# A change to a kernel

A Trainium2 kernel in raw Bass. Each change is traced through the code before it is run; then its result is given, and at the end why.

## The inputs

From the reference program:

~~~python
D_MODEL = 1024
BATCH = 1
SEQ = 512
DEPTH = 1
PLE_DIM = 256
MIX_WIDTH = D_MODEL
ATTN_WIDTH = MIX_WIDTH // 2
SGU_WIDTH = MIX_WIDTH - ATTN_WIDTH
HEAD_DIM = 64
N_ATTN_HEADS = ATTN_WIDTH // HEAD_DIM
N_SGU_GROUPS = 4
SGU_GROUP_DIM = SGU_WIDTH // N_SGU_GROUPS
SGU_CHUNK = 128
DILATION_PAIRS = ((128, 1), (512, 4), (2048, 16))
QBLK = 128
D_FF = ((8 * D_MODEL + 3 * 256 - 1) // (3 * 256)) * 256
PROJ_COLS = 3 * ATTN_WIDTH + 2 * SGU_WIDTH
EPS = 1e-6
NEG = -1e30
DEPTH_2 = 2
N_MIXERS = 2
N_A_LAYERS = (DEPTH_2 + 1) // 2
N_B_LAYERS = DEPTH_2 // 2
Q_BLOCK = 128
SB_HEADS = 16
SB_HEAD_DIM = D_MODEL // SB_HEADS
DSA_HEADS = 16
DSA_LATENT = 128
DSA_V_DIM = D_MODEL // DSA_HEADS
IDX_HEADS = 8
IDX_DIM = 64
TOPK_MAX = 256
DSA_IN = DSA_HEADS * DSA_LATENT + DSA_LATENT + IDX_HEADS * IDX_DIM + IDX_DIM + IDX_HEADS
NUM_BUCKETS = 32
MAX_DISTANCE = 128
FFN_DIM = 2816
CONV_W = 3
RMS_EPS = 1e-6
NEG_2 = -1e30
_drawn_inputs = setup_inputs
def setup_inputs(seed=0):
    out = dict(first_inputs(seed))
    for name, value in second_inputs(seed + 1).items():
        if name != "x":
            out[name + "_2"] = value
    return out
def setup_inputs(seed=0):
    import zlib
    import numpy as np
    out = dict(_drawn_inputs(seed))
    spreads = {}
    factors = {'sgu_ln_g': 3.478,
     'sgu_ln_b': 6.822,
     'b_pe_gate': 8.0,
     'ada_b_2': 6.372,
     'norm_mix_2': 6.356,
     'norm_ffn_2': 4.896,
     'dsa_q_norm_2': 8.0,
     'dsa_k_norm_2': 8.0,
     'rel_bias_2': 5.067,
     'ffn_conv_b_2': 8.0}
    for name, (base, spread) in spreads.items():
        noise = np.random.default_rng([zlib.crc32(name.encode()), seed]).standard_normal(out[name].shape)
        drawn = base * np.exp(spread * noise) if base else spread * noise
        out[name] = __import__('jax').numpy.asarray(drawn.astype(out[name].dtype))
    for name, factor in factors.items():
        out[name] = (out[name] * factor).astype(out[name].dtype)
    return out
~~~

## The kernel

This version passes the check below. Parts that the changes do not touch are left out, as marked.

~~~python
from contextlib import ExitStack
import math
import numpy as np
import concourse.bass as bass
from concourse import mybir
F32 = mybir.dt.float32
F32R = mybir.dt.float32r
BF16 = mybir.dt.bfloat16
U32 = mybir.dt.uint32
ACT = mybir.ActivationFunctionType
ALU = mybir.AluOpType
P = 128
S = 512
D = 1024
DC = D // P
TT = S // P
# ... lines 17 to 23 left out
D_HEADS, D_LAT, D_V = 16, 128, 64
IDX_HEADS, IDX_DIM = 8, 64
# ... lines 26 to 37 left out
PHASES = [("z", 4), ("u", 4), ("q", 4), ("k", 4), ("v", 4), ("out1", 8), ("gu1", 2 * FC), ("down1", FC),
          ("pe_proj", 2), ("pe_gate", 8),
          ("bq", 8), ("bk", 8), ("bv", 8), ("out2", 8), ("gu2", 2 * FC), ("down2", FC),
          ("qi", 4), ("ki", 1), ("lat", 1), ("dq", 16), ("uv", 1), ("out3", 8), ("gu3", 2 * FC), ("down3", FC)]
# ... lines 42 to 47 left out
TILES = [("z", "act", 4), ("u", "act", 4), ("q", "act", 4), ("k", "act", 4), ("v", "act", 4), ("out1", "act", 8),
         ("gu1", "dve", 44), ("pe_proj", "act", 8), ("pe_gate", "act", 8), ("bq", "act", 8), ("bk", "act", 8),
         ("bv", "act", 8), ("out2", "x", 8), ("gu2", "dve", 44), ("qi", "act", 4), ("ki", "act", 1),
         ("lat", "act", 1), ("dq", "act", 16), ("uv", "act", 8), ("out3", "x", 8), ("gu3", "dve", 44)]
# ... lines 52 to 56 left out
SPLITS = [("pre_mix", 8), ("sgu", 4), ("attn", 4), ("pre_ffn", 8), ("down1", FC), ("p", 2), ("pe_gate", 8), ("mix0", 8),
          ("battn", 8), ("ffn0", 8), ("down2", FC), ("mix1", 8), ("dattn", 8), ("ffn1", 8), ("down3", FC)]
# ... lines 59 to 62 left out
POOL_LOWS = ["pre_mix", "pre_ffn", "mix0", "ffn0", "mix1", "ffn1"]
# ... lines 64 to 68 left out
NORM_GROUPS = {"pre_mix": (8,), "sgu": (4,), "attn": (3, 1), "post_mix": (7, 1), "pre_ffn": (2, 2, 2, 1, 1),
               "post_ffn": (2, 2, 2, 1, 1), "mix0": (7, 1), "ffn0": (7, 1), "mix1": (2, 2, 2, 1, 1), "ffn1": (7, 1)}
# ... lines 71 to 77 left out
    before = 0
# ... lines 79 to 83 left out
T_AT = {"pre_mix": 0, "sgu": 8, "attn": 12, "pre_ffn": 16, "mix0": 24, "ffn0": 32, "mix1": 40, "ffn1": 48}
VECS = [("ln_pre_mix", 8), ("attn_out_norm", 4), ("sgu_out_norm", 4), ("ln_post_mix", 8), ("ln_pre_ffn", 8),
        ("ln_post_ffn", 8), ("b_pe_gate", 8), ("norm_mix_2", 16), ("norm_ffn_2", 16), ("ada_b_2", 2 * MOD),
        ("dsa_q_norm_2", 1), ("dsa_k_norm_2", 1), ("conv", 2 * FC * 8)]
VEC, _n = {}, 0
for _name, _count in VECS:
    VEC[_name] = _n
# ... lines 91 to 97 stand in the diff
        return (stack or ctx).enter_context(nc.sbuf_tensor(name, shape, dt))
    def sem(name):
        return ctx.enter_context(nc.semaphore(name))
    with ctx:
        x = sb("x", [P, DC, S])
        a_hi = sb("a_hi", [P, DC, S], F32R)
        a_lo = sb("a_lo", [P, DC, S], F32R)
# ... lines 105 to 107 left out
        big = sb("big", [P, 24, S])
        tmp = sb("tmp", [P, 4, S])
        y = sb("y", [P, DC, S])
        bias = sb("bias", [P, DC, S])
        squares = sb("squares", [P, 2, S])
        square_sum = sb("square_sum", [P, 2, S])
        diag = sb("diag", [P, TT, P])
        rms = sb("rms", [P, 5, TT])
# ... lines 116 to 123 left out
        kq_gain = sb("kq_gain", [P, 1])
        ada_part = sb("ada_part", [P, ADA_STEP])
        n_stat = 2 * D_HEADS * TT
        neg_max = sb("neg_max", [P, n_stat])
        den = sb("den", [P, n_stat])
        rden = sb("rden", [P, n_stat])
# ... lines 130 to 138 stand in the diff
            sgu_g = sb("sgu_g", [P, P], F32, first)
            sgu_b = sb("sgu_b", [P, P], F32, first)
            bs = sb("bs", [P, GROUPS, P], F32, first)
            ws = sb("ws", [P, GROUPS, P], F32, first)
        with ExitStack() as second:
            probs_t = sb("probs_t", [P, 4, S], F32, second)
# ... lines 145 to 147 left out
        with ExitStack() as second:
            k_lat = sb("k_lat", [P, S], F32, second)
            not_selected = sb("not_selected", [P, TT, S], BF16, second)
            lat_hi = sb("lat_hi", [P, S], F32R, second)
            lat_lo = sb("lat_lo", [P, S], F32R, second)
            ctx.push(second.pop_all())
        bank = [ctx.enter_context(nc.psum_tensor(f"bank{i}", [P, S], F32)) for i in range(8)]
        rstd_bank = bank[5]
        ident = consts[:, 0, :]
# ... lines 157 to 162 left out
        q_rms = squares[:, 0, 0:5 * D_HEADS * TT].rearrange("p (k n) -> p k n", k=5)
# ... lines 164 to 167 left out
        def f32(ap):
            return ap.bitcast(F32)
        raw_landed = [sem(f"raw_landed{j}") for j in range(RAW)]
        zeroed = sem("zeroed")
        split_begun = sem("split_begun")
        high_ready = sem("high_ready")
        split_ready = sem("split_ready")
        block_done = sem("block_done")
        banks_free = {"act": sem("banks_free_act"), "dve": sem("banks_free_dve")}
        down_done = sem("down_done")
# ... lines 178 to 184 stand in the diff
        rms_ready, inverse_step, diag_ready, rstd_ready = sem("rms_ready"), sem("inverse_step"), sem("diag_ready"), sem("rstd_ready")
        scaled_ready, hi_ready, lo_ready, lo_pool_ready = sem("scaled_ready"), sem("hi_ready"), sem("lo_ready"), sem("lo_pool_ready")
        x_ready = sem("x_ready")
        z_step, z_std, z_normed = sem("z_step"), sem("z_std"), sem("z_normed")
        ws_masked = sem("ws_masked")
        mixed_ready, mixed_step, sgu_ready = sem("mixed_ready"), sem("mixed_step"), sem("sgu_ready")
        post_step = sem("post_step")
        silu_ready, conv_base, conv_step, hidden_ready = sem("silu_ready"), sem("conv_base"), sem("conv_step"), sem("hidden_ready")
        cond_ready, ada_done, ada_copied, mods_ready = sem("cond_ready"), sem("ada_done"), sem("ada_copied"), sem("mods_ready")
        ada_landed = [sem(f"ada_landed{j}") for j in range(4)]
        pe_ready, gate_ready, gate_step = sem("pe_ready"), sem("gate_ready"), sem("gate_step")
# ... lines 196 to 202 stand in the diff
        lat_split, uv_ready, selected, top_step = sem("lat_split"), sem("uv_ready"), sem("selected"), sem("top_step")
        def freed(name, n):
            eng, before = FREED[name]
            if eng == "x":
                return x_ready, X_AT[name] + n
            return banks_free[eng], 4 + before[eng] + n
        def low_done(name, c):
            if name not in POOL_LOWS:
                return lo_ready, LOW_AT[name] + c + 1
            return (lo_pool_ready, POOL_AT[name] + c // 2 + 1) if c % 2 else (lo_ready, LOW_AT[name] + c // 2 + 1)
        def pe_begin(pe, name):
            before = FREED[name][1]
            pe.wait_ge(banks_free["act"], 4 + before["act"])
            pe.wait_ge(banks_free["dve"], 4 + before["dve"])
        def pe_three_passes(pe, o, lhs_hi, lhs_lo, rhs_hi, rhs_lo, start, stop, **kw):
            pe.matmul(o, lhs_hi, rhs_hi, start=start, stop=False, **kw)
            pe.matmul(o, lhs_hi, rhs_lo, start=False, stop=False, **kw)
            return pe.matmul(o, lhs_lo, rhs_hi, start=False, stop=stop, **kw)
        def pe_tile(pe, name, j, i, first_bank=0, norm=None):
            s = (START[name] + j) % SPLIT
            pe.wait_ge(split_ready, START[name] + 1 + i)
            counter, value = freed(name, i - 3)
            pe.wait_ge(counter, value)
            for k in range(DC):
                if norm and k == DC - 2:
                    pe_sum_group(pe, norm, 0)
                m = pe_three_passes(pe, bank[(j + first_bank) % 4][:], w_hi[:, s, k * P:(k + 1) * P], w_lo[:, s, k * P:(k + 1) * P],
                                    a_hi[:, k, :], a_lo[:, k, :], k == 0, k == DC - 1)
            m.then_inc(block_done, 1)
        def pe_tile_pair(pe, name, j, chunks, high, low, start=True, stop=True):
# ... lines 233 to 236 left out
            for k in chunks:
                cols = slice(k * P, (k + 1) * P)
                pe.wait_ge(*high(k))
                for o, s in tiles:
                    pe.matmul(o[:], w_hi[:, s, cols], a_hi[:, k, :], start=start and k == chunks[0], stop=False, skip_group_check=True)
                    pe.matmul(o[:], w_lo[:, s, cols], a_hi[:, k, :], start=False, stop=False, skip_group_check=True)
                pe.wait_ge(*low(k))
                for o, s in tiles:
                    last = stop and k == chunks[-1]
                    m = pe.matmul(o[:], w_hi[:, s, cols], a_lo[:, k, :], start=False, stop=last, skip_group_check=True)
                    if last:
                        m.then_inc(block_done, 1)
        def pe_tiles(pe, name, split=None, norm=None):
            n = COUNT[name]
            pe_begin(pe, name)
            done = 0
            if split == "attn":
                for j in (0, 2):
                    pe_tile_pair(pe, name, j, range(4, 8), lambda k: (hi_ready, SPLIT_AT["sgu"] + k - 3), lambda k: low_done("sgu", k - 4), stop=False)
                    if j == 0:
                        pe_spread(pe, "attn")
                for j in (0, 2):
                    pe_tile_pair(pe, name, j, range(4), lambda k: (hi_ready, SPLIT_AT["attn"] + k + 1), lambda k: low_done("attn", k), start=False)
                done = 4
            elif split is not None:
                pe_tile_pair(pe, name, 0, range(DC), lambda k: (hi_ready, SPLIT_AT[split] + k + 1), lambda k: low_done(split, k))
                for j in range(2, 4):
                    pe_tile(pe, name, j, j)
# ... lines 265 to 272 left out
        def pe_token_tiles(pe, name, halves=1):
            pe_begin(pe, name)
            for h in range(halves):
                for b in range(4):
# ... lines 277 to 279 left out
                    for t in range(TT):
                        if h and b == 0:
                            pe.wait_ge(*freed(name, t + 1))
                        for k2 in range(2):
                            k = 2 * b + k2
                            hi, lo = w_hi[:, s, k2 * S:(k2 + 1) * S], w_lo[:, s, k2 * S:(k2 + 1) * S]
                            xh, xl = a_hi[:, k, t * P:(t + 1) * P], a_lo[:, k, t * P:(t + 1) * P]
                            if name == "z" and t == 0:
                                pe.wait_ge(*low_done("pre_mix", k))
                            m = pe_three_passes(pe, bank[t][:], xh, xl, hi, lo, k == 0, k == DC - 1)
                    m.then_inc(block_done, 1)
        def sum_columns(name):
            return (bank[0] if name in ("post_ffn", "mix1") else bank[4])[:, 0:TT]
        def pe_sum_group(pe, name, g):
# ... lines 294 to 298 left out
            for t in range(TT):
# ... lines 300 to 309 left out
        def pe_down(pe, name, n, norm=None):
            def chunk(j, i, start=False, stop=False):
                hi, lo = (first_hi, first_lo) if start else (a_hi[:, j, :], a_lo[:, j, :])
# ... lines 313 to 315 left out
                for c in (4, 5, 6, 7, 0, 1, 2, 3) if start else range(DC):
                    if start and c == 0:
                        pe_begin(pe, {"down1": "pe_proj", "down2": "qi", "down3": "end"}[name])
                    m = pe_three_passes(pe, bank[c][:], w_hi[:, s, c * P:(c + 1) * P], w_lo[:, s, c * P:(c + 1) * P],
# ... lines 320 to 331 left out
            for i in range(FC // 4 * 4, FC):
                chunk(i % 4, i, stop=i == FC - 1)
        def attention(name, heads):
            sems = {k: sem(f"{name}_{k}") for k in
                    ("scores", "scaled", "masked", "exp", "rden", "normed", "turned", "copied", "out", "evac")}
            units = [(2 * pair + side, i) for pair in range(heads // 2) for i in range(TT) for side in range(2)]
# ... lines 338 to 343 stand in the diff
        def pe_attention(pe, sems, units, queries, keys, values, probs, mask, evacuated, read="masked"):
            n = len(units)
            for step in range(n + 4):
                if step < n:
                    h, i = units[step]
                    cols = P * (i + 1)
# ... lines 350 to 356 left out
                if 3 <= step < n + 3:
# ... lines 358 to 362 left out
                    for j in range(i + 1):
                        m = pe.transpose(bank[(3, 5)[u % 2]][:, j * P:(j + 1) * P], tmp[:, u % 4, j * P:(j + 1) * P], ident)
# ... lines 365 to 377 left out
        def dve_attention(v, sems, units, tables, base, low=None, scaled=False):
            for step in range(len(units) + 5):
                if low is not None and step >= 5 and units[step - 5][0] % 2 and units[step - 5][1] == TT - 1:
                    low(v, units[step - 5][0] // 2)
                if step < len(units):
# ... lines 383 to 388 left out
                    v.tensor_tensor_reduce(tmp[:, u % 4, 0:cols], (tmp[:, u % 4, :] if scaled else bank[u % 3])[:, 0:cols], tables(h, cols),
                                           -1.0, 3e38, ALU.add, ALU.min, neg_max[:, base + u:base + u + 1]).then_inc(sems["masked"], 1)
                if 1 <= step <= len(units):
# ... lines 392 to 397 left out
                    v.tensor_scalar(tmp[:, u % 4, 0:cols], tmp[:, u % 4, 0:cols], rden[:, base + u:base + u + 1], None,
                                    ALU.mult).then_inc(sems["normed"], 1)
        def act_attention(a, sems, units, probs, base, evacuate, scale=None):
            late = scale is not None
            for step in range(len(units) + 3 + late):
                if late and step < len(units):
# ... lines 404 to 409 left out
                    a.activation(tmp[:, u % 4, 0:cols], bank[u % 3][:, 0:cols], ACT.Copy, scale=scale(h, i)).then_inc(sems["scaled"], 1)
                if late <= step < len(units) + late:
# ... lines 412 to 415 left out
                    a.activation(tmp[:, u % 4, 0:cols], tmp[:, u % 4, 0:cols], ACT.Exp, bias=neg_max[:, base + u:base + u + 1],
                                 scale=-1.0, accum_out=den[:, base + u:base + u + 1]).then_inc(sems["exp"], 1)
                if 1 + late <= step <= len(units) + late:
# ... lines 419 to 424 left out
                    a.activation(probs(u)[:, 0:cols], bank[(3, 5)[u % 2]][:, 0:cols], ACT.Copy).then_inc(sems["copied"], 1)
# ... lines 426 to 431 left out
        b_z, b_neg, b_exp, b_ln, b_sp, b_hi, b_lo, b_e, b_a, b_out, b_evac = (
            sem(f"b_{k}") for k in ("scores", "neg_abs", "exp", "ln", "softplus", "high", "low", "logits", "weights", "out", "evac"))
# ... lines 434 to 513 left out
        def dve_low_of_bank(v, name, c, b):
            v.wait_ge(hi_ready, SPLIT_AT[name] + c + 1)
            v.tensor_tensor(a_lo[:, c, :], b[:], f32(a_hi[:, c, :]), ALU.subtract).then_inc(lo_ready, 1)
        def act_stick(a):
            for step in range(B_HEADS + 2):
# ... lines 519 to 533 left out
                if step >= 2:
# ... lines 535 to 537 left out
                    a.activation(big[rows, h - h % 2, :], bank[4][rows, :], ACT.Copy).then_inc(b_evac, 1)
# ... lines 539 to 542 left out
        def act_square(a, name, c, src):
# ... lines 544 to 553 left out
            a.activation(dst, src, ACT.Square).then_inc(sq_ready, 1)
# ... lines 555 to 571 left out
        def dve_diag(v, name, add=True, wait=True):
# ... lines 573 to 580 left out
        def dve_add_square(v, name, c):
            g, place, added = square_place(name, c)
            if place:
# ... lines 584 to 587 left out
                v.tensor_tensor(group, group, squares[:, added % 2, :], ALU.add).then_inc(sq_added, 1)
# ... lines 589 to 594 left out
        def write_low(e, sem_done, split, c, shift=None, first=0):
            e.wait_ge(hi_ready, SPLIT_AT[split] + c + 1)
            hi, lo = f32(a_hi[:, first + c, :]), a_lo[:, first + c, :]
            if shift is None:
                e.tensor_tensor(lo, tmp[:, c % 4, :], hi, ALU.subtract).then_inc(sem_done, 1)
            else:
                e.scalar_tensor_tensor(lo, tmp[:, c % 4, :], shift(c), hi, ALU.add, ALU.subtract).then_inc(sem_done, 1)
        def dve_scale_split(v, name, split, chunks, srcs, gain, shift=None, first=0):
            shared = split in POOL_LOWS
            for c in range(chunks + 1):
                if c < chunks:
                    if shared and c in (5, 7):
                        v.wait_ge(*low_done(split, c - 4))
                    v.scalar_tensor_tensor(tmp[:, c % 4, :], srcs(c), gain(c), rstd_bank[:], ALU.mult, ALU.mult).then_inc(scaled_ready, 1)
                if c >= 1 and not (shared and c % 2 == 0):
                    write_low(v, lo_ready, split, c - 1, shift, first)
        def act_high(a, name, chunks, shift=None, first=0):
            for c in range(chunks):
                a.wait_ge(scaled_ready, T_AT[name] + c + 1)
                if shift is None:
                    a.activation(a_hi[:, first + c, :], tmp[:, c % 4, :], ACT.Copy).then_inc(hi_ready, 1)
                elif c % 2 == 0:
                    a.activation(a_hi[:, first + c, :], tmp[:, c % 4, :], ACT.Identity, bias=shift(c)).then_inc(hi_ready, 1)
                else:
                    a.activation(a_hi[:, first + c, :], tmp[:, c % 4, :], ACT.Identity, bias=shift(c))
                    a.activation(tmp[:, c % 4, :], tmp[:, c % 4, :], ACT.Identity, bias=shift(c)).then_inc(hi_ready, 1)
        first_hi, first_lo = lat_hi[:], lat_lo[:]
        def act_split_first_hidden(a, name):
# ... lines 623 to 626 left out
            a.activation(first_hi, big[:, 0, :], ACT.Copy).then_inc(hi_ready, 1)
        def dve_split_first_hidden(v, name):
            v.wait_ge(hi_ready, SPLIT_AT[name] + 1)
            v.tensor_tensor(first_lo, big[:, 0, :], f32(first_hi), ALU.subtract).then_inc(lo_ready, 1)
        def act_split_hidden(a, name):
            for t in range(1, FC):
# ... lines 633 to 640 left out
                a.activation(a_hi[:, t % 4, :], big[:, t, :], ACT.Copy).then_inc(hi_ready, 1)
        def dve_split_hidden(v, name):
            for t in range(1, FC):
                v.wait_ge(hi_ready, SPLIT_AT[name] + t + 1)
                v.tensor_tensor(a_lo[:, t % 4, :], big[:, t, :], f32(a_hi[:, t % 4, :]), ALU.subtract).then_inc(lo_ready, 1)
# ... lines 646 to 652 left out
        def _(sp):
            for j in range(X_PARTS):
                part = slice(j * DC // X_PARTS, (j + 1) * DC // X_PARTS)
                sp.dma_start(x[:, part, :], x_in[:, part, :]).then_inc(x_landed[j], 16)
            sp.dma_start(vecs[:], vecs_in).then_inc(vecs_landed, 16)
            for j in range(RAW):
                sp.dma_start(raw[:, j, :], stream_in[j]).then_inc(raw_landed[j], 16)
            def load(j, b):
                sp.wait_ge(split_ready, b - (RAW - 1))
                sp.dma_start(raw[:, j, :], stream_in[bass.ds(b, 1)].rearrange("o p n -> (o p) n")).then_inc(raw_landed[j], 16)
# ... lines 663 to 672 left out
        def _(pool):
            def split(j, s, b, turn, wait=True):
# ... lines 675 to 680 left out
                pool.tensor_tensor(w_lo[:, s, :], raw[:, j, :], f32(w_hi[:, s, :]), ALU.subtract).then_inc(split_ready, 1)
# ... lines 682 to 709 left out
            for h in range(B_HEADS):
                for n in (1, 2, 0):
# ... lines 712 to 714 left out
                    pool.tensor_tensor(sp_low(h, n), soft_buf(h, n), f32(sp_high(h, n)), ALU.subtract).then_inc(b_lo, 1)
# ... lines 716 to 723 left out
        def _(pe):
# ... lines 725 to 735 left out
            pe.wait_ge(z_normed, 2 * 16 + TT)
            pe.wait_ge(ws_masked, 1)
            for g in range(GROUPS):
                if g == 3:
                    pe.wait_ge(mixed_step, 1)
                for i in range(TT):
# ... lines 742 to 767 left out
            pe_begin(pe, "pe_proj")
            pe.wait_ge(*low_done("p", 1))
            for b in range(2):
                s = (START["pe_proj"] + b) % SPLIT
                pe.wait_ge(split_ready, START["pe_proj"] + b + 1)
                for t in range(4):
                    pe.wait_ge(*freed("pe_proj", 4 * b + t - 3))
                    for k in range(2):
                        o = (2 * t + k) * P
                        m = pe_three_passes(pe, bank[t][:], w_hi[:, s, o:o + P], w_lo[:, s, o:o + P],
                                            a_hi[:, 4 + k, :], a_lo[:, 4 + k, :], k == 0, k == 1)
# ... lines 779 to 787 left out
            pe.wait_ge(zeroed, 4)
            pe_stick(pe)
            pe_tiles(pe, "out2", "battn", norm="ffn0")
            pe_norm(pe, "ffn0", 1)
            pe_tiles(pe, "gu2", "ffn0")
            pe_down(pe, "down2", 1, norm="mix1")
# ... lines 794 to 811 stand in the diff
                          start=True, stop=True).then_inc(index_ready, 1)
            def head_sum(m):
                pe.wait_ge(qsq_ready, m + 1)
                for t in range(TT):
# ... lines 816 to 825 stand in the diff
                head_sum(i)
                for n in range(4 * i, min(4 * i + 4, 3 * IDX_HEADS)):
                    index_scores(n)
            head_sum(D_HEADS)
            pe_begin(pe, "uv")
            pe.wait_ge(lat_split, 3)
            s = START["uv"] % SPLIT
            pe.wait_ge(split_ready, START["uv"] + 1)
            for h in range(2):
                for t in range(TT):
                    pe.wait_ge(*freed("uv", 4 * h + t - 3))
                    m = pe_three_passes(pe, bank[t][:], lat_hi[:, t * P:(t + 1) * P], lat_lo[:, t * P:(t + 1) * P],
# ... lines 838 to 845 left out
            pe_attention(pe, d_sems, d_units,
                         lambda h, i: big[:, h, i * P:(i + 1) * P],
                         lambda h, cols: k_lat[:, 0:cols],
# ... lines 849 to 851 left out
                         lambda c: low_done("dattn", c), read="scaled")
# ... lines 853 to 856 left out
        def act_tile(a, name, n, b, dst, func=ACT.Copy, **kw):
            a.wait_ge(block_done, b + 1)
            a.activation(dst, bank[n % 4][:], func, **kw).then_inc(banks_free["act"], 1)
        def act_query_pair(a, name, c, scale):
            a.wait_ge(block_done, START[name] + c + 1)
            for half in range(2):
                rows = slice(64 * half, 64 * half + 64)
                m = a.activation(big[rows, 2 * c + half, :], bank[c % 4][rows, :], ACT.Copy, scale=scale)
            m.then_inc(banks_free["act"], 1)
        def ada_load(a, n, m):
            a.dma_start(y_flat[:, m * D:(m + 1) * D], ada_in[bass.ds(n, 1)].rearrange("o p k -> (o p) k")).then_inc(ada_landed[m], 16)
        def act_conv(a, layer):
            phase = "gu2" if layer == 0 else "gu3"
            a.preload_act_table(ACT.Silu)
            def turn(r, split=False):
                for jj in range(2):
                    a.wait_ge(hidden_ready, layer * FC + jj + 1 + 2 * r)
                    for g in range(2):
# ... lines 875 to 877 left out
                        a.activation(tmp[:, n, :], bank[n][:], ACT.Identity, bias=vecs[:, bass.ds(r * 16 + (col + 3), 1)],
                                     scale=vecs[:, bass.ds(r * 16 + (col + 2), 1)]).then_inc(conv_base, 1)
                    counter, value = freed(phase, 2 * jj + 1)
                    a.wait_ge(counter, value + 4 * r)
                    a.activation(tmp[:, 2 * jj, :], tmp[:, 2 * jj, :], ACT.Silu).then_inc(silu_ready, 1)
# ... lines 883 to 892 left out
        def act_stream_squares(a, name, n, tile_ready, done):
            for c in range(DC):
# ... lines 895 to 897 left out
                a.activation(y[:, c, :], b, ACT.Copy).then_inc(done, 1)
        @block.scalar
        def _(a):
            a.dma_start(consts[:], consts_in).then_inc(consts_landed, 16)
            a.sem_inc(banks_free["act"], 4)
            a.sem_inc(banks_free["dve"], 4)
            a.sem_inc(hidden_ready, 2)
            act_squares(a, "pre_mix", [x[:, c, :] for c in range(DC)], lambda c: (x_landed[c * X_PARTS // DC], 16))
            a.preload_act_table(ACT.Sqrt)
            a.dma_start(big[0:BUCKETS, 20:22, :].rearrange("p c s -> p (c s)")[:, 0:SPAN], onehot_in).then_inc(onehot_landed, 16)
            a.dma_start(big[0:BUCKETS, 20:22, :].rearrange("p c s -> p (c s)")[:, SPAN:SPAN + D_HEADS], rel_in).then_inc(onehot_landed, 16)
            act_rms(a, "pre_mix")
            a.dma_start(sgu_g[:], sgu_g_in.partition_broadcast(P)).then_inc(rows_landed, 16)
            a.dma_start(sgu_b[:], sgu_b_in.partition_broadcast(P)).then_inc(rows_landed, 16)
# ... lines 912 to 918 stand in the diff
            a.wait_ge(rel_row, 1)
            for n in range(2):
                a.activation(y_flat[0:D_HEADS, n * (SPAN // 2):(n + 1) * (SPAN // 2)], bank[6 + n][0:D_HEADS, 0:SPAN // 2],
                             ACT.Copy).then_inc(rel_copied, 1)
            a.wait_ge(rel_copied, 2)
            a.dma_start(scratch, y_flat[0:D_HEADS, 0:SPAN]).then_inc(rel_stored, 16)
            for t in range(TT):
# ... lines 926 to 928 left out
            a.wait_ge(cond_landed, 16)
# ... lines 930 to 944 left out
            for t in range(TT):
                act_tile(a, "v", t, START["v"] + 3, big[:, 8 + t, :])
            act_rms(a, "sgu")
            def a_evacuate(a, c):
                a.activation(big[:, c, :], bank[6 + c % 2][:], ACT.Copy).then_inc(a_sems["evac"], 1)
# ... lines 950 to 954 left out
            act_stream_squares(a, "post_mix", 4, lambda c: a.wait_ge(block_done, START["out1"] + c + 1), banks_free["act"])
# ... lines 956 to 960 left out
            def silu_turn(r, split=False):
                for jj in range(2):
# ... lines 963 to 966 left out
                    a.activation(tmp[:, 2 * jj, :], bank[2 * jj][:], ACT.Silu).then_inc(silu_ready, 1)
# ... lines 968 to 973 left out
            a.wait_ge(p_landed, 16)
            for k in range(2):
                a.activation(a_hi[:, 4 + k, :], big[:, 22 + k, :], ACT.Copy).then_inc(hi_ready, 1)
# ... lines 977 to 979 left out
            for c in range(DC):
# ... lines 981 to 984 left out
                a.activation(big[:, c, :], bank[c % 4][:], ACT.Copy).then_inc(banks_free["act"], 1)
            for c in range(DC):
                a.wait_ge(x_ready, X_AT["post_ffn"] + c + 1)
                a.activation(a_hi[:, c, :], x[:, c, :], ACT.Copy).then_inc(hi_ready, 1)
            for c in range(DC):
                if c >= 4:
                    a.wait_ge(x_ready, X_AT["pe_gate"] + c - 3)
                act_tile(a, "pe_gate", c, START["pe_gate"] + c, tmp[:, c % 4, :], ACT.Sigmoid, bias=vec("b_pe_gate", c))
# ... lines 993 to 1002 left out
            for h in range(2):
                for t in range(TT):
                    act_tile(a, "bv", t, START["bv"] + 4 * h + 3, (tmp, probs_t)[h][:, t, :])
            act_stick(a)
            a.wait_ge(b_e, 3 * B_HEADS)
            for c in range(DC):
                a.wait_ge(b_evac, 2 * c + 2)
                a.activation(a_hi[:, c, :], big[:, 2 * c, :], ACT.Copy).then_inc(hi_ready, 1)
# ... lines 1011 to 1018 left out
            act_split_hidden(a, "down2")
            act_x_squares(a, "mix1", "down2")
            act_rms(a, "mix1")
            act_high(a, "mix1", DC, shift=lambda c: mod(1, 0, c))
            for c in range(4):
# ... lines 1024 to 1042 stand in the diff
                if n >= 4:
# ... lines 1044 to 1049 stand in the diff
                    a.wait_ge(inverse_step, 5 * 9 + 1)
                    a.activation(rms[:, 0, :], rms[:, 1, :], ACT.Sqrt).then_inc(qrms_ready, 1)
                for n in range(4 * m - 4, min(4 * m, 3 * IDX_HEADS)):
                    index_relu(n)
            a.wait_ge(inverse_step, 5 * 10 + 1)
            a.activation(q_rms[:, 0, :], q_rms[:, 1, :], ACT.Sqrt).then_inc(qrms_ready, 1)
            a.wait_ge(selected, 4)
            for h in range(2):
                for t in range(TT):
# ... lines 1059 to 1062 left out
                    a.activation(big[:, 16 + 2 * t + h, :], bank[t][:], ACT.Copy).then_inc(banks_free["act"], 1)
            def d_evacuate(a, c):
                a.activation(a_hi[:, c, :], bank[6 + c % 2][:], ACT.Copy).then_inc(hi_ready, 1)
            a.wait_ge(inverse_step, 5 * 11)
            act_attention(a, d_sems, d_units, lambda u: probs_t[:, u % 4, :], n_stat // 2, d_evacuate,
                          scale=lambda h, i: q_rms[:, 1, h * TT + i:h * TT + i + 1])
# ... lines 1069 to 1073 left out
        def dve_post_norm(v, name, n, norm=None):
            g = "ln_" + name
            for c in range(DC + 1):
                if c < DC:
                    v.scalar_tensor_tensor(tmp[:, c % 4, :], y[:, c, :], vec(g, c), rstd_bank[:], ALU.mult, ALU.mult).then_inc(post_step, 1)
                if c >= 1:
                    v.wait_ge(post_step, DC * n + c)
                    v.tensor_tensor(x[:, c - 1, :], x[:, c - 1, :], tmp[:, (c - 1) % 4, :], ALU.add).then_inc(x_ready, 1)
# ... lines 1082 to 1088 left out
        def dve_conv(v, layer):
            phase = "gu2" if layer == 0 else "gu3"
            def turn(r, split=False):
                for jj in range(2):
                    for g in range(2):
# ... lines 1094 to 1096 left out
                        v.scalar_tensor_tensor(tmp[:, n, 1:S], bank[n][:, 0:S - 1], vecs[:, bass.ds(r * 16 + (col + 1), 1)],
                                               tmp[:, n, 1:S], ALU.mult, ALU.add).then_inc(conv_step, 1)
                        v.wait_ge(conv_step, layer * 2 * FC + n + 1 + 4 * r)
                        v.scalar_tensor_tensor(tmp[:, n, 2:S], bank[n][:, 0:S - 2], vecs[:, bass.ds(r * 16 + col, 1)],
                                               tmp[:, n, 2:S], ALU.mult, ALU.add).then_inc(banks_free["dve"], 1)
# ... lines 1102 to 1104 left out
                    v.tensor_tensor(big[:, bass.ds(r * 2 + jj, 1), :].rearrange("p o s -> p (o s)"), tmp[:, 2 * jj, :],
                                    tmp[:, 2 * jj + 1, :], ALU.mult).then_inc(hidden_ready, 1)
# ... lines 1107 to 1111 left out
        def dve_residual(v, update, layer, which, ready, n, norm=None):
# ... lines 1113 to 1124 left out
        def _(v):
            v.wait_ge(consts_landed, 16)
            v.tensor_copy(ident_b[:], ident).then_inc(masks_ready, 1)
# ... lines 1128 to 1133 left out
            v.wait_ge(rows_landed, 64)
# ... lines 1135 to 1147 left out
            for n in range(16):
                t, g = n // 4, n % 4
                zg = big[:, 16 + t, g * P:(g + 1) * P]
                v.tensor_scalar(zg, zg, z_mv[:, n, 0:1], z_rstd[:, n:n + 1], ALU.subtract, ALU.mult).then_inc(z_normed, 1)
# ... lines 1152 to 1159 left out
            for g in range(GROUPS):
                v.wait_ge(mixed_ready, g + 1)
                v.tensor_tensor(tmp[:, g, :].rearrange("p (t i) -> p t i", t=TT), bank[5 + g % 3][:].rearrange("p (t i) -> p t i", t=TT),
                                bs[:, g, :].unsqueeze(1).broadcast_to([P, TT, P]), ALU.add).then_inc(mixed_step, 1)
# ... lines 1164 to 1166 left out
                v.tensor_tensor(big[:, 12 + g, :], big[:, 12 + g, :], tmp[:, g, :], ALU.mult).then_inc(sgu_ready, 1)
# ... lines 1168 to 1185 left out
            def product_turn(r, split=False):
                for jj in range(2):
                    v.wait_ge(silu_ready, jj + 1 + 2 * r)
                    v.wait_ge(block_done, START["gu1"] + 2 * jj + 2 + 4 * r)
                    v.tensor_tensor(big[:, bass.ds(r * 2 + jj, 1), :].rearrange("p o s -> p (o s)"), tmp[:, 2 * jj, :],
                                    bank[2 * jj + 1][:], ALU.mult).then_inc(banks_free["dve"], 2)
# ... lines 1192 to 1213 left out
            for k in range(2):
                v.wait_ge(hi_ready, SPLIT_AT["p"] + k + 1)
                v.tensor_tensor(a_lo[:, 4 + k, :], big[:, 22 + k, :], f32(a_hi[:, 4 + k, :]), ALU.subtract).then_inc(lo_ready, 1)
            dve_diag(v, "post_ffn")
            dve_post_norm(v, "post_ffn", 1)
            for c in range(DC):
                v.wait_ge(hi_ready, SPLIT_AT["pe_gate"] + c + 1)
                v.tensor_tensor(a_lo[:, c, :], x[:, c, :], f32(a_hi[:, c, :]), ALU.subtract).then_inc(lo_ready, 1)
            for c in range(DC):
                v.wait_ge(*freed("pe_gate", c + 1))
                v.tensor_tensor(tmp[:, c % 4, :], tmp[:, c % 4, :], big[:, c, :], ALU.mult).then_inc(gate_step, 1)
                v.wait_ge(gate_step, c + 1)
                v.tensor_tensor(x[:, c, :], x[:, c, :], tmp[:, c % 4, :], ALU.add).then_inc(x_ready, 1)
# ... lines 1227 to 1233 left out
            for c in range(DC):
                v.wait_ge(hi_ready, SPLIT_AT["battn"] + c + 1)
                v.tensor_tensor(a_lo[:, c, :], big[:, 2 * c, :], f32(a_hi[:, c, :]), ALU.subtract).then_inc(lo_ready, 1)
            dve_residual(v, "out2", 0, 2, lambda c: v.wait_ge(block_done, START["out2"] + c + 1), 4, "ffn0")
            dve_diag(v, "ffn0", add=False)
            dve_scale_split(v, "ffn0", "ffn0", DC, lambda c: x[:, c, :], lambda c: gains[:, 1, c:c + 1], lambda c: mod(0, 3, c))
            dve_conv(v, 0)
            dve_split_hidden(v, "down2")
# ... lines 1242 to 1252 stand in the diff
            for i in range(1, TT):
                v.memset(big[:, 20 + i, 0:i * P], 0.0).then_inc(index_init, 1)
                v.tensor_copy(big[:, 20 + i, i * P:(i + 1) * P], causal).then_inc(index_init, 1)
            v.tensor_copy(not_selected[:, 0, 0:P], causal).then_inc(selected, 1)
            v.tensor_scalar(kq_gain[:], vec("dsa_k_norm_2", 0), vec("dsa_q_norm_2", 0), D_LAT ** -0.5, ALU.mult, ALU.mult).then_inc(lat_split, 1)
            def index_add(n):
                i, h = 1 + n // IDX_HEADS, n % IDX_HEADS
                cols = P * (i + 1)
                v.wait_ge(relu_ready, n + 1)
                if n == 0:
                    v.wait_ge(wi_taken, 1)
# ... lines 1264 to 1266 left out
                v.scalar_tensor_tensor(big[:, 20 + i, 0:cols], probs_t[:, n % 4, 0:cols], wi[:, i, h:h + 1], big[:, 20 + i, 0:cols],
                                       ALU.mult, ALU.add).then_inc(index_added, 1)
            def top_round(n):
# ... lines 1270 to 1272 left out
                if turn == 0:
                    v.wait_ge(index_added, i * IDX_HEADS)
# ... lines 1275 to 1283 left out
            dve_inverse(v, rms, head_sums[:, 0:TT], D_LAT, (qrms_ready, 1), 9)
            dve_write_diag(v).then_inc(k_diag_ready, 1)
            v.wait_ge(lat_split, 2)
            v.wait_ge(*freed("lat", 1))
            v.tensor_tensor(lat_lo[:], k_lat[:], f32(lat_hi[:]), ALU.subtract).then_inc(lat_split, 1)
            v.wait_ge(k_rstd_ready, 1)
            v.scalar_tensor_tensor(k_lat[:], k_lat[:], kq_gain[:, 0:1], rstd_bank[:], ALU.mult, ALU.mult).then_inc(k_scaled, 1)
            for i in range(1, TT):
                for n in range((i - 1) * IDX_HEADS, i * IDX_HEADS):
                    index_add(n)
                    if i > 1:
                        for turn in range(2):
                            top_round((i - 2) * (TOPK // 8) + 2 * (n % IDX_HEADS) + turn)
# ... lines 1297 to 1299 left out
            dve_inverse(v, q_rms, head_sums[:, TT:TT * (D_HEADS + 1)], D_LAT, (qrms_ready, 2), 10)
# ... lines 1301 to 1310 left out
def constant_tiles():
    i = np.arange(P)
    row, col = i[:, None], i[None, :]
    tiles = {"ident": row == col, "ones": np.ones((P, P)), "neg_ones": -np.ones((P, P)),
             "neg_suffix": np.where(row >= col, -1.0, 0.0), "upper": col >= row,
             "causal": np.where(col > row, NEG, 0.0), "strict": np.where(row >= col, NEG, 0.0)}
    return np.stack([np.asarray(tiles[n], np.float32) for n in CONSTS], axis=1)
def first_bias():
    p, m = np.arange(P)[:, None], np.arange(S)[None, :]
# ... lines 1320 to 1322 left out
    slopes = 2.0 ** (-8.0 * (np.arange(A_HEADS) + 1.0) / A_HEADS)
    b = -slopes[None, :, None] * dist[:, None, :] + np.log(np.maximum(count, 1))[:, None, :]
    return np.where(valid[:, None, :], b, NEG).astype(np.float32)
def bucket_onehot():
    dist = np.maximum(np.arange(SPAN) - (P - 1), 0)
    exact = BUCKETS // 2
    nf = np.maximum(dist, 1).astype(np.float32)
    large = exact + (np.log(nf / np.float32(exact)) / np.float32(math.log(MAX_DIST / exact)) * (BUCKETS - exact)).astype(np.int32)
    bucket = np.where(dist < exact, dist, np.minimum(large, BUCKETS - 1))
    hot = (np.arange(BUCKETS)[:, None] == bucket[None, :]) & (np.arange(SPAN) >= P - 1)[None, :]
    return hot.astype(np.float32)
def tile_blocks(w):
    k, n = w.shape
    return w.reshape(k // P, P, n // P, P).transpose(2, 1, 0, 3).reshape(n // P, P, k)
def token_blocks(w):
    k, n = w.shape
    return w.reshape(k // 256, 2, P, n // S, S).transpose(3, 0, 2, 1, 4).reshape(-1, P, BLOCK)
def chunked(v):
    return v.reshape(-1, P).T
def pair_blocks(w):
    n = w.shape[1] // 2
    return np.stack([tile_blocks(w[:, :n]), tile_blocks(w[:, n:])], axis=1).reshape(-1, P, BLOCK)
def weight_stream(a):
    w_in, sb_in, dsa = a["w_in"][0], a["sb_w_in_2"][0], a["dsa_w_in_2"][0]
    o1 = D_HEADS * D_LAT
    o2 = o1 + D_LAT
    o3 = o2 + IDX_HEADS * IDX_DIM
    o4 = o3 + IDX_DIM
    ki = dsa[:, o3:o4]
    parts = {
        "q": tile_blocks(w_in[:, 0:ATT]), "k": tile_blocks(w_in[:, ATT:2 * ATT]), "v": token_blocks(w_in[:, 2 * ATT:3 * ATT]),
        "u": tile_blocks(w_in[:, 3 * ATT:4 * ATT]), "z": token_blocks(w_in[:, 4 * ATT:5 * ATT]),
        "out1": tile_blocks(a["w_out"][0]), "gu1": pair_blocks(a["w_gate_up"][0]), "down1": a["w_down"][0].reshape(FC, P, D),
        "pe_proj": a["w_pe_proj"][0].reshape(2, P, 2, 4, P).transpose(2, 1, 3, 0, 4).reshape(2, P, BLOCK),
        "pe_gate": tile_blocks(a["w_pe_gate"][0]),
# ... lines 1358 to 1364 stand in the diff
    }
    return np.concatenate([parts[name] for name, _ in PHASES], axis=0)
def vectors(a):
    conv_w = a["ffn_conv_w_2"].reshape(2, 3, 2, FC, P)
    conv_b = a["ffn_conv_b_2"].reshape(2, 1, 2, FC, P)
    conv = np.concatenate([conv_w, conv_b], axis=1).transpose(4, 0, 3, 2, 1).reshape(P, -1)
    parts = [conv if name == "conv" else chunked(a[name]) for name, _ in VECS]
    return np.concatenate(parts, axis=1)
def feature_major(t, n):
    return t.reshape(S, n, P).transpose(2, 1, 0)
def kernel(**inputs):
# ... lines 1376 to 1382 stand in the diff
        "vecs": vectors(a),
        "stream": weight_stream(a),
        "ada": a["ada_w_2"].reshape(2, D, MOD, P).transpose(0, 2, 3, 1).reshape(2 * MOD, P, D),
        "consts": constant_tiles(),
# ... lines 1387 to 1393 stand in the diff
        "ws": a["w_spatial"][0].transpose(2, 0, 1),
        "c": a["c_2"][0],
    }
    arrays = {f"in_{k}": np.ascontiguousarray(v) for k, v in arrays.items()}
    nc = bacc.Bacc("TRN2", target_bir_lowering=False, num_devices=1, dynamic_dma_scratch_size=1024)
    args = [nc.dram_tensor(k, v.shape, F32, kind="ExternalInput").ap() for k, v in arrays.items()]
    scratch = nc.dram_tensor("rel_rows", (D_HEADS, SPAN), F32, kind="Internal").ap()
    out = nc.dram_tensor("out", (P, DC, S), F32, kind="ExternalOutput").ap()
    two_blocks(nc, *args, scratch, out)
    r = run_bass_kernel_spmd(nc, [arrays], core_ids=[0])
    got = r.results[0]["out"]
    return got.transpose(2, 1, 0).reshape(1, S, D)
~~~

## The check

Each version is built for the chip and then run in the instruction-level simulator with its race detector on. The run must end, and the outputs must be finite and agree with the reference within bounds. A version can fail by a data race, a semaphore race, a deadlock, NaN or inf, wrong values, a read of memory that it has not written, or a refusal by the build. The simulator fills memory that was never written with NaN and refuses most reads of bytes that still belong to an earlier tile. The race detector takes semaphore waits and drains, with what follows from them, as order. Queue order serves between TensorE's matmuls and transposes, except in the row-tile case below; on another engine it does not order a compute instruction's write after an earlier compute instruction's read, whatever the distance. It also counts as data races, when nothing orders them, two engines on one PSUM bank and 32-partition quadrant, reads included; two matmuls from different row tiles of one tiling mode into one bank and quadrant; and two Pool instructions in which different Q7 cores both read or both write the same 16 partitions, the cores being counted from each operand's start partition. A wait on an engine's compute instruction covers its earlier compute instructions. Most reads of SBUF or PSUM bytes last written under another tensor's name are refused, padding included.

## Change 1, to the kernel above

~~~diff
--- before.py
+++ after.py
@@ -91,7 +91,7 @@
     _n += _count
 N_VECS = _n
 CONSTS = ["ident", "ones", "neg_ones", "neg_suffix", "upper", "causal", "strict"]
-def two_blocks(nc, x_in, p_in, vecs_in, stream_in, ada_in, consts_in, bias_in, onehot_in, rel_in, wi_in,
+def two_blocks(nc, x_in, p_in, vecs_in, stream_in, ada_in, consts_in, bias_in, onehot_in, rel_in,
                sgu_g_in, sgu_b_in, bs_in, ws_in, c_in, scratch, out):
     ctx = ExitStack()
     def sb(name, shape, dt=F32, stack=None):
@@ -130,9 +130,6 @@
         z_stat = sb("z_stat", [P, 16, 6])
         z_mv = sb("z_mv", [P, 16, 2])
         z_rstd = sb("z_rstd", [P, 16])
-        wi_raw = sb("wi_raw", [P, DC * IDX_HEADS])
-        wi_hi = sb("wi_hi", [P, DC, IDX_HEADS], F32R)
-        wi_lo = sb("wi_lo", [P, DC, IDX_HEADS], F32R)
         wi = sb("wi", [P, TT, IDX_HEADS])
         top8 = sb("top8", [P, 8])
         with ExitStack() as first:
@@ -178,7 +175,7 @@
         down_taken = sem("down_taken")
         vecs_landed, consts_landed, bias_landed = sem("vecs_landed"), sem("consts_landed"), sem("bias_landed")
         x_landed = [sem(f"x_landed{j}") for j in range(X_PARTS)]
-        rows_landed, cond_landed, p_landed, wi_landed = sem("rows_landed"), sem("cond_landed"), sem("p_landed"), sem("wi_landed")
+        rows_landed, cond_landed, p_landed = sem("rows_landed"), sem("cond_landed"), sem("p_landed")
         onehot_landed = sem("onehot_landed")
         masks_ready = sem("masks_ready")
         sq_ready, sq_added, group_used = sem("sq_ready"), sem("sq_added"), sem("group_used")
@@ -196,7 +193,7 @@
         index_init = sem("index_init")
         rel_row, rel_copied, rel_stored, tables_landed = sem("rel_row"), sem("rel_copied"), sem("rel_stored"), sem("tables_landed")
         out_stored = sem("out_stored")
-        wi_split, wi_ready, wi_taken = sem("wi_split"), sem("wi_ready"), sem("wi_taken")
+        wi_rows, wi_ready, wi_taken = sem("wi_rows"), sem("wi_ready"), sem("wi_taken")
         relu_ready, index_ready, index_added = sem("relu_ready"), sem("index_ready"), sem("index_added")
         qsq_ready, qsum_ready, qrms_ready = sem("qsq_ready"), sem("qsum_ready"), sem("qrms_ready")
         k_diag_ready, k_rstd_ready, k_scaled = sem("k_diag_ready"), sem("k_rstd_ready"), sem("k_scaled")
@@ -338,6 +335,7 @@
             return sems, units
         a_sems, a_units = attention("a", A_HEADS)
         d_sems, d_units = attention("d", D_HEADS)
+        index_rows = squares[IDX_DIM:IDX_DIM + IDX_HEADS, 1, :]
         head_sums = bank[7][:, TT * IDX_HEADS:TT * IDX_HEADS + (D_HEADS + 1) * TT]
         def out_bank(h):
             return bank[6 + (h // 2) % 2]
@@ -794,18 +792,13 @@
             pe_norm(pe, "mix1", 2)
             pe_tiles(pe, "qi", "mix1")
             pe_tiles(pe, "ki")
-            pe.wait_ge(wi_split, 2)
-            for t in range(TT):
-                for k in range(DC):
-                    m = pe_three_passes(pe, bank[7][:, t * 8:(t + 1) * 8], a_hi[:, k, t * P:(t + 1) * P],
-                                        a_lo[:, k, t * P:(t + 1) * P], wi_hi[:, k, :], wi_lo[:, k, :], k == 0, k == DC - 1)
-            m.then_inc(wi_ready, 1)
             def index_scores(n):
                 i, h = 1 + n // IDX_HEADS, n % IDX_HEADS
                 cols = P * (i + 1)
                 if n == 0:
                     pe.wait_ge(*freed("ki", 1))
                     pe.wait_ge(index_init, 8)
+                    pe.wait_ge(wi_taken, 1)
                 if n >= 2:
                     pe.wait_ge(relu_ready, n - 1)
                 pe.matmul(bank[(4, 6)[n % 2]][:, 0:cols], big[:, 16 + h // 2, i * P:(i + 1) * P], tmp[:, 2 + h % 2, 0:cols],
@@ -816,10 +809,14 @@
                     p = pe.matmul(head_sums[:, m * TT + t:m * TT + t + 1], tmp[:, m % 2, t * P:(t + 1) * P], ones[:, 0:1],
                                   start=t == 0, stop=True, skip_group_check=True)
                 p.then_inc(qsum_ready, 1)
-            pe_begin(pe, "lat")
-            pe_tile(pe, "lat", 0, 0)
+            pe_tile(pe, "lat", 0, 0, first_bank=1)
+            pe.wait_ge(wi_rows, 1)
+            for t in range(TT):
+                m = pe.transpose(bank[4][:, t * IDX_HEADS:(t + 1) * IDX_HEADS], index_rows[:, t * P:(t + 1) * P],
+                                 ident[IDX_DIM:IDX_DIM + IDX_HEADS, IDX_DIM:IDX_DIM + IDX_HEADS])
+            m.then_inc(wi_ready, 1)
             for i in range(D_HEADS):
-                pe_tile(pe, "dq", i % 4, i, first_bank=1)
+                pe_tile(pe, "dq", i % 4, i, first_bank=2)
                 if i == 1:
                     pe.wait_ge(k_diag_ready, 1)
                     pe.matmul(rstd_bank[:], ones, diag[:].rearrange("p t i -> p (t i)"), start=True, stop=True).then_inc(k_rstd_ready, 1)
@@ -912,7 +909,6 @@
             a.dma_start(bs[:].rearrange("p g i -> p (g i)"), bs_in.partition_broadcast(P)).then_inc(rows_landed, 16)
             a.dma_start(ws[:], ws_in).then_inc(rows_landed, 16)
             a.dma_start(cond[:], c_in.partition_broadcast(P)).then_inc(cond_landed, 16)
-            a.dma_start(wi_raw[:], wi_in).then_inc(wi_landed, 16)
             a.dma_start(bias[:], bias_in).then_inc(bias_landed, 16)
             a.dma_start(big[:, 22:24, :], p_in).then_inc(p_landed, 16)
             act_high(a, "pre_mix", DC)
@@ -1024,19 +1020,17 @@
                 act_tile(a, "qi", c, START["qi"] + c, big[:, 16 + c, :])
             a.wait_ge(block_done, START["ki"] + 1)
             a.activation(tmp[0:64, 2, :], bank[0][0:64, :], ACT.Copy)
-            a.activation(tmp[64:P, 3, :], bank[0][64:P, :], ACT.Copy).then_inc(banks_free["act"], 1)
-            a.wait_ge(wi_ready, 1)
-            a.activation(wi[:].rearrange("p t h -> p (t h)"), bank[7][:, 0:TT * IDX_HEADS], ACT.Copy,
-                         scale=IDX_HEADS ** -0.5).then_inc(wi_taken, 1)
+            a.activation(index_rows, bank[0][IDX_DIM:IDX_DIM + IDX_HEADS, :], ACT.Copy).then_inc(wi_rows, 1)
+            a.activation(tmp[64:P, 3, :], bank[0][0:64, :], ACT.Copy).then_inc(banks_free["act"], 1)
             def head_square(m):
                 b = START["lat"] if m == 0 else START["dq"] + m - 1
                 a.wait_ge(block_done, b + 1)
                 if m >= 2:
                     a.wait_ge(qsum_ready, m - 1)
-                a.activation(tmp[:, m % 2, :], bank[m % 4][:], ACT.Square).then_inc(qsq_ready, 1)
+                a.activation(tmp[:, m % 2, :], bank[(m + 1) % 4][:], ACT.Square).then_inc(qsq_ready, 1)
                 if m == 0:
-                    a.activation(lat_hi[:], bank[0][:], ACT.Copy).then_inc(lat_split, 1)
-                a.activation(k_lat[:] if m == 0 else big[:, m - 1, :], bank[m % 4][:], ACT.Copy).then_inc(banks_free["act"], 1)
+                    a.activation(lat_hi[:], bank[1][:], ACT.Copy).then_inc(lat_split, 1)
+                a.activation(k_lat[:] if m == 0 else big[:, m - 1, :], bank[(m + 1) % 4][:], ACT.Copy).then_inc(banks_free["act"], 1)
             def index_relu(n):
                 cols = P * (2 + n // IDX_HEADS)
                 a.wait_ge(index_ready, n + 1)
@@ -1044,6 +1038,9 @@
                     a.wait_ge(index_added, n - 3)
                 a.activation(probs_t[:, n % 4, 0:cols], bank[(4, 6)[n % 2]][:, 0:cols], ACT.Relu).then_inc(relu_ready, 1)
             head_square(0)
+            a.wait_ge(wi_ready, 1)
+            a.activation(wi[:].rearrange("p t h -> p (t h)"), bank[4][:, 0:TT * IDX_HEADS], ACT.Copy,
+                         scale=IDX_HEADS ** -0.5).then_inc(wi_taken, 1)
             for m in range(1, D_HEADS + 1):
                 head_square(m)
                 if m == 1:
@@ -1242,11 +1239,7 @@
             dve_residual(v, "down2", 0, 5, lambda c: wait_down(v, 1, c), 8, "mix1")
             dve_diag(v, "mix1", add=False)
             dve_scale_split(v, "mix1", "mix1", DC, lambda c: x[:, c, :], lambda c: gains[:, 2, c:c + 1], lambda c: mod(1, 0, c))
-            v.wait_ge(wi_landed, 16)
-            v.tensor_copy(wi_hi[:].rearrange("p k h -> p (k h)"), wi_raw[:]).then_inc(wi_split, 1)
-            v.wait_ge(wi_split, 1)
-            v.tensor_tensor(wi_lo[:].rearrange("p k h -> p (k h)"), wi_raw[:], f32(wi_hi[:]).rearrange("p k h -> p (k h)"),
-                            ALU.subtract).then_inc(wi_split, 1)
+            v.wait_ge(*low_done("mix1", DC - 2))
             v.wait_ge(*low_done("mix1", DC - 1))
             v.memset(tmp[64:P, 2, :], 0.0).then_inc(index_init, 1)
             v.memset(tmp[0:64, 3, :], 0.0).then_inc(index_init, 1)
@@ -1358,7 +1351,7 @@
         "bq": tile_blocks(sb_in[:, 0:D]), "bk": tile_blocks(sb_in[:, D:2 * D]), "bv": token_blocks(sb_in[:, 2 * D:3 * D]),
         "out2": tile_blocks(a["sb_w_out_2"][0]),
         "gu2": pair_blocks(a["ffn_w_up_2"][0]), "down2": a["ffn_w_down_2"][0].reshape(FC, P, D),
-        "qi": tile_blocks(dsa[:, o2:o3]), "ki": tile_blocks(np.concatenate([ki, ki], axis=1)), "lat": tile_blocks(dsa[:, o1:o2]),
+        "qi": tile_blocks(dsa[:, o2:o3]), "ki": tile_blocks(np.concatenate([ki, dsa[:, o4:], ki[:, IDX_HEADS:]], axis=1)), "lat": tile_blocks(dsa[:, o1:o2]),
         "dq": tile_blocks(dsa[:, 0:o1]), "uv": a["dsa_w_uv_2"][0].transpose(1, 0, 2).reshape(1, P, BLOCK),
         "out3": tile_blocks(a["dsa_w_out_2"][0]),
         "gu3": pair_blocks(a["ffn_w_up_2"][1]), "down3": a["ffn_w_down_2"][1].reshape(FC, P, D),
@@ -1376,7 +1369,6 @@
     import concourse.bacc as bacc
     from concourse.bass_utils import run_bass_kernel_spmd
     a = {k: np.asarray(v) for k, v in inputs.items()}
-    wi = a["dsa_w_in_2"][0][:, -IDX_HEADS:]
     arrays = {
         "x": feature_major(a["x"][0], DC),
         "p": feature_major(a["p"][0, 0], PLE // P),
@@ -1387,7 +1379,6 @@
         "bias": first_bias(),
         "onehot": bucket_onehot(),
         "rel": a["rel_bias_2"],
-        "wi": wi.reshape(DC, P, IDX_HEADS).transpose(1, 0, 2).reshape(P, DC * IDX_HEADS),
         "sgu_g": a["sgu_ln_g"][0],
         "sgu_b": a["sgu_ln_b"][0],
         "bs": a["b_spatial"][0].reshape(-1),
~~~

### Trace

1. Hunks in order.
- The `wi_in` argument goes, with `wi_raw`, `wi_hi` and `wi_lo` (SBUF shrinks). Semaphores `wi_landed` and `wi_split` go and `wi_rows` appears.
- `index_rows = squares[64:72, 1, :]` is a new alias.
- PE: the direct wi matmuls into bank 7 columns 0-31 go, and `index_scores(0)` waits `wi_taken`. `lat` loses `pe_begin` and moves to bank 1. Four transposes write bank 4 columns 0-31. `dq` uses `first_bank=2`.
- ACT: the wi load goes. Bank 0 rows 64-71 are copied to `index_rows`, and `tmp[64:P, 3]` now reads bank 0 rows 0-63. `head_square` uses bank `(m + 1) % 4`. The wi copy reads bank 4 after `head_square(0)`.
- DVE: the wi split goes, and a wait on `low_done("mix1", 6)` comes.
- Host: the `ki` block is ki, wi, ki[:, 8:]. The `wi` array goes.

2. Argument order. The arrays now run `onehot`, `rel`, `sgu_g`, and the signature runs `onehot_in, rel_in, sgu_g_in`. They match. No printed line still names a removed object.

3. Weight block. `ki` has 64 columns, `dsa[:, o4:]` has 8 because `DSA_IN` ends with `IDX_HEADS`, and `ki[:, 8:]` has 56. The sum is 128, one tile. Bank 0 then holds ki at partitions 0-63, wi transposed at 64-71, and filler at 72-127. The filler is read by nobody: `tmp[0:64, 2]`, `index_rows` and `tmp[64:P, 3]` read rows 0-63, 64-71 and 0-63. Both tmp copies hold ki, as the scores need.

4. Operand legality on ACT. The last copy reads partitions 0-63 and writes 64-127, both 64 long and starting on a quadrant. The Trainium skill takes partitions from dim 0 of each operand with its own start address, and states no rule that ACT's input and output starts agree. Each operand is one regular pattern with a start at a multiple of 32, so nothing stated is broken; a small build risk stays. `index_rows` starts at 64 on both sides with 8 partitions in F32.

5. Bank of `lat`. Could removing `pe_begin` expose bank 1? Let B be the act frees before `lat`, counted without the initial 4. `qi` tiles 0-3 bring the count to B-4, B-3, B-2, B-1, and `ki` to B. `freed("lat", -3)` demands 4+B-3, so `qi` tile 1, bank 1's last user, is evacuated. `pe_tiles(pe, "ki")` also calls `pe_begin`, which already asked for all four `qi` frees. The removed dve wait cannot ask more than an earlier one, since no dve-counted phase lies between `gu2` and `lat`.

6. Banks of `dq`. Its base is B+1.
- i=0: bank 2, count ≥ B-2, so `qi` 2 is free.
- i=1: bank 3, ≥ B-1, `qi` 3.
- i=2: bank 0, ≥ B, `ki`. That increment sits on the third bank 0 read, and a wait on it covers the earlier two.
- i=3: bank 1, ≥ B+1, `lat`.
- i=4: bank 2, ≥ B+2, `dq` 0.
- i=15: bank 1, ≥ B+13, which is `dq` 11, bank (11+2)%4 = 1.

The ACT reader for `dq` m-1 uses (m+1)%4, equal to (m-1+2)%4; m=0 uses bank 1 like `lat`, and `lat_hi` also reads bank 1. `uv` still starts with `pe_begin`.

7. The transposes. Input [8,128] at partition 64, identity `ident[64:72, 64:72]`, output [128,8]: `in.T @ identity` fits, all F32, and both operands start at 64, a legal row tile. Columns t*8+h match `"p t h -> p (t h)"`. Each clears written bits in bank 4, not data, and none accumulates. All four share one row tile. The next PE writer of bank 4 is `index_scores(0)`, which waits `wi_taken`, so neither ACT's read nor the row-tile change can overlap it.

8. Earlier use of bank 4. `down2` wrote it and DVE's residual read it. PE waited for `low_done` of mix1 in `qi`; those DVE increments follow the residual. `sum_columns("mix1")` is bank 0, and the norm broadcast is bank 5. `head_sums` stays in bank 7 at column 32 on; its t==0 start clears bits and t=1..3 overwrite columns, so the missing wi columns do not matter.

9. `squares[64:72, 1, :]`. Could an old reader be pending? Mix1 squares are consumed by DVE adds or PE sums before mix1's rstd, and ACT writes `index_rows` only after `block_done` of `ki`, behind those. `q_rms` is slot 0, columns 0-319, so it is disjoint. PE's read waits `wi_rows`. The next ACT reuse in ffn1 comes after ACT's `wait_ge(wi_ready, 1)`. Other aliases in the omitted lines near `q_rms` cannot be read.

10. DVE memsets. The `wi_split` wait used to cover DVE's own earlier reads. Now `memset(tmp[64:P, 2])` follows DVE's `write_low` of chunk 6, which read tmp slot 2. Is write-after-read ordered? `v.wait_ge(*low_done("mix1", DC - 2))` is that instruction's own `lo_ready` increment. It is the last DVE low, since c=8 is skipped and chunk 7 belongs to Pool, covered by the second wait. It covers the older DVE reads of `big` in the hidden split too. `index_init` totals 2+6 = 8 as PE asks.

11. Deadlock walk.
- PE: `ki`, `lat`, wait `wi_rows`, transposes, `dq` 0, `head_sum(0)` needing `qsq_ready` 1, then scores 0 needing `wi_taken`.
- ACT: after `ki` it gives `wi_rows`, `head_square(0)` needs `lat`, then it waits `wi_ready`, which PE gives before `dq` 0, and gives `wi_taken`.
- ACT `head_square(1)` needs `dq` 0, already issued. Its rms step needs DVE's inverse, fed by `head_sum(0)`. Relus 0-3 need no `index_added`, so scores 2 and 3 proceed and PE reaches the k rstd matmul DVE wants.

No cycle appears. Each new semaphore has one incrementer and one value.

12. Values. wi is scaled by `IDX_HEADS ** -0.5` at evacuation as before. The three products are the same high/low set with operands exchanged; fp32 transposing keeps them. Only a summation difference near a top-k tie could show.

13. Weighing. No fault follows from the printed lines. The riskiest new access is ACT's read of bank 4 against index score 0, closed by `pe.wait_ge(wi_taken, 1)`; the memset of tmp slot 2 is closed by the added low wait. The remainder is the partition-shifted copy and the 8-row transpose at partition 64. The forecast is a pass.

Verdict before the run: it passes the check (chance of passing: 87 in 100).

### Result

The version passed the check. It also gave the right result on a Trainium2 chip.

## Why change 1 passed

A near version failed with a data race:

~~~text
RaceCondition: Single-core race (core 0)
WRITE(tmp) without proper synchronization with prior op READ(tmp) which is DVE instruction #979, but this WRITE is only synchronized with DVE instructions through #978.
[cut]
~~~

From that version to this one:

~~~diff
--- before.py
+++ after.py
@@ -799,4 +799,5 @@
                     pe.wait_ge(*freed("ki", 1))
                     pe.wait_ge(index_init, 8)
+                    pe.wait_ge(wi_taken, 1)
                 if n >= 2:
                     pe.wait_ge(relu_ready, n - 1)
@@ -812,5 +813,5 @@
             pe.wait_ge(wi_rows, 1)
             for t in range(TT):
-                m = pe.transpose(bank[7][:, t * IDX_HEADS:(t + 1) * IDX_HEADS], index_rows[:, t * P:(t + 1) * P],
+                m = pe.transpose(bank[4][:, t * IDX_HEADS:(t + 1) * IDX_HEADS], index_rows[:, t * P:(t + 1) * P],
                                  ident[IDX_DIM:IDX_DIM + IDX_HEADS, IDX_DIM:IDX_DIM + IDX_HEADS])
             m.then_inc(wi_ready, 1)
@@ -1039,5 +1040,5 @@
             head_square(0)
             a.wait_ge(wi_ready, 1)
-            a.activation(wi[:].rearrange("p t h -> p (t h)"), bank[7][:, 0:TT * IDX_HEADS], ACT.Copy,
+            a.activation(wi[:].rearrange("p t h -> p (t h)"), bank[4][:, 0:TT * IDX_HEADS], ACT.Copy,
                          scale=IDX_HEADS ** -0.5).then_inc(wi_taken, 1)
             for m in range(1, D_HEADS + 1):
@@ -1239,4 +1240,5 @@
             dve_diag(v, "mix1", add=False)
             dve_scale_split(v, "mix1", "mix1", DC, lambda c: x[:, c, :], lambda c: gains[:, 2, c:c + 1], lambda c: mod(1, 0, c))
+            v.wait_ge(*low_done("mix1", DC - 2))
             v.wait_ge(*low_done("mix1", DC - 1))
             v.memset(tmp[64:P, 2, :], 0.0).then_inc(index_init, 1)
~~~

The most fragile spot is `v.memset(tmp[64:P, 2, :], 0.0)`. For mix1, `dve_scale_split` ends at c=7 with the chunk 7 scale and then `write_low` of chunk 6, which reads `tmp[:, 6 % 4, :]`, slot 2. At c=8 the low is skipped, because Pool writes chunk 7's low.

The remaining wait, `low_done("mix1", DC - 1)`, is Pool's. It follows `hi_ready` of chunk 7, which follows the chunk 7 scale, so it covers DVE only through that scale. That fits the near version's message: likely #978 is the scale, #979 the chunk 6 low, and the WRITE the memset. The message does not name the writer.

`v.wait_ge(*low_done("mix1", DC - 2))` waits on the chunk 6 low's own `lo_ready` increment. The rule comes from the check's text: queue order on an engine other than TensorE does not order a write after an earlier read. The old `wi_split` wait, on a later DVE instruction, gave this cover before.

The other edit closes a second risk. With wi in bank 7, `head_sum(0)` waits only `qsq_ready`, which ACT raises before its wi read, so PE could write that bank during the read (not run as a reported fault). Bank 4 with `pe.wait_ge(wi_taken, 1)` prevents this.

The trace in hindsight. The forecast was right. Step 10 decided it: it named the slot 2 read by the chunk 6 low, noted that Pool owns chunk 7, and closed the write with the added wait. Step 7 closed bank 4 with `wi_taken`.

The `freed` counts, dq 15 in bank 1 after dq 11, and `index_init` at 2+6 = 8 all recount correctly.

The result settles the doubts of steps 4 and 13: the copy from partitions 0-63 to 64-127 and the 8-row transpose at partition 64 build and run, on the chip too. It also settles step 12's worry over values near a top-k tie for the tested inputs. Step 9 rested partly on left-out lines for the users of `squares`.

To carry over. When a change removes DVE work whose semaphore wait came just before a DVE overwrite, find the last DVE read of that buffer and check that a remaining wait covers that very instruction, since a wait on Pool's share may reach only the DVE instruction before it.
